# A change to a kernel

A Trainium2 kernel in raw Bass. Each change is traced through the code before it is run; then its result is given, and at the end why.

## The inputs

From the reference program:

~~~python
D_MODEL = 1024
BATCH = 1
SEQ = 1024
DEPTH = 2
BLOCK = 128
A_WIDTH = D_MODEL // 2
A_HEAD_DIM = 64
A_HEADS = A_WIDTH // A_HEAD_DIM
A_KV_HEADS = A_HEADS // 4
WINDOW = 128
B_WIDTH = D_MODEL - A_WIDTH
SSM_GROUP = 16
SSM_GROUPS = B_WIDTH // SSM_GROUP
SSM_STATE = 64
DT_MIN = 0.001
DT_MAX = 0.1
C_WIDTH = D_MODEL
C_HEADS = A_HEADS
C_HEAD_DIM = C_WIDTH // C_HEADS
C_KV_HEADS = C_HEADS // 4
IDX_HEADS = 8
IDX_DIM = 64
TOPK_MAX = 256
NUM_BUCKETS = 32
REL_MAX_DIST = 1024
EPS = 1e-6
NEG_INF = -1e30
EVEN_SPLITS = (A_WIDTH, A_KV_HEADS * A_HEAD_DIM, A_KV_HEADS * A_HEAD_DIM, A_WIDTH, B_WIDTH, B_WIDTH)
ODD_SPLITS = (C_WIDTH, C_KV_HEADS * C_HEAD_DIM, C_KV_HEADS * C_HEAD_DIM, C_WIDTH,
              IDX_HEADS * IDX_DIM, IDX_DIM, IDX_HEADS)
N_EVEN = (DEPTH + 1) // 2
N_ODD = DEPTH // 2
DEPTH_2 = 1
D_PLE = 256
D_MIX = 2 * D_MODEL
D_SSM = D_MIX // 2
D_CONF = D_MIX - D_SSM
SSM_HEAD_DIM = 64
SSM_HEADS = D_SSM // SSM_HEAD_DIM
SSM_GROUPS_2 = 2
CHUNK = 128
def setup_inputs(seed=0):
    out = dict(first_inputs(seed))
    for name, value in second_inputs(seed + 1).items():
        if name != "x":
            out[name + "_2"] = value
    return out
def setup_inputs(seed=0):
    import zlib
    import numpy as np
    out = dict(_drawn_inputs(seed))
    spreads = {}
    factors = {'norm_g': 3.657,
     'ev_q_norm_g': 8.0,
     'ev_k_norm_g': 8.0,
     'ev_sinks': 6.021,
     'ev_ssm_log_dt': 3.846,
     'ev_ssm_a_re': 8.0,
     'ev_ssm_a_im': 3.855,
     'ev_ssm_b_re': 5.034,
     'ev_ssm_b_im': 5.046,
     'ev_ssm_c_re': 5.084,
     'ev_ssm_c_im': 5.119,
     'ev_glu_b': 8.0,
     'od_q_norm_g': 8.0,
     'od_k_norm_g': 8.0}
    for name, (base, spread) in spreads.items():
        noise = np.random.default_rng([zlib.crc32(name.encode()), seed]).standard_normal(out[name].shape)
        drawn = base * np.exp(spread * noise) if base else spread * noise
        out[name] = __import__('jax').numpy.asarray(drawn.astype(out[name].dtype))
    for name, factor in factors.items():
        out[name] = (out[name] * factor).astype(out[name].dtype)
    return out
~~~

## The kernel

This version passes the check below. Parts that the changes do not touch are left out, as marked.

~~~python
import math
import numpy as np
import concourse.bass as bass
from concourse import mybir
F32 = mybir.dt.float32
BF16 = mybir.dt.bfloat16
F32R = mybir.dt.float32r
I32 = mybir.dt.int32
ALU = mybir.AluOpType
ACT = mybir.ActivationFunctionType
AX = mybir.AxisListType
T = 1024
NB = 8
KB = 1024
# ... lines 15 to 38 left out
PANELS = EVEN_P + ODD_P + SEC_P
TWICE = ("eo", "oo", "sc", "pg")
CH_OFF = {}
# ... lines 42 to 49 left out
PANEL_AT = {n: i for i, (n, _, _) in enumerate(PANELS)}
# ... lines 51 to 57 left out
    held, prior = {}, []
    for p, s in enumerate(slot):
        prior.append(held.get(s))
        held[s] = p
# ... lines 62 to 97 left out
    def wait_ge(self, sem, value):
        if sem is not None and self.waited.get(sem.name, 0) < value:
            self.e.wait_ge(sem, value)
            self.waited[sem.name] = value
class Ring:
    def __init__(self, k, name, items, after=None):
        self.k, self.name, self.items, self.n = k, name, items, 0
        self.after, self.holder = after or [None] * len(items), [None] * len(items)
    def take(self, *use):
        i = self.n % len(self.items)
        self.n += 1
        self.k.counted[("slot", self.name) + use] = i
        self.k.counted[("before", self.name) + use] = self.holder[i] or ("first", i)
        self.holder[i] = use
        return self.items[i]
    def __getitem__(self, use):
        return self.items[self.k.known.get(("slot", self.name) + use, 0)]
    def freed(self, *use):
        before = self.k.known.get(("before", self.name) + use, ("first", 0))
        if before[0] == "first":
            event = self.after[before[1]]
            return self.k.at(*event) if event else (None, 0)
        return self.k.at("free", self.name, *before)
# ... lines 121 to 124 left out
        self.sems, self.count, self.newest, self.mine = {}, {}, {}, None
        self.pe, self.act, self.dve = Engine(nc.tensor), Engine(nc.scalar), Engine(nc.vector)
        self.pool, self.sp = Engine(nc.gpsimd), Engine(nc.sync)
# ... lines 128 to 132 left out
        self.XH, self.XL = self.tile(self.X0, [8, 1024], F32R), self.tile(self.X0 + 32 * KB, [8, 1024], F32R)
        o = self.C0
        self.ident = self.tile(o, [128]); o += 512
# ... lines 136 to 141 left out
        self.epsc = self.tile(o, [32]); o += 128
        self.tiny = self.tile(o, [256]); o += 1024
        self.small = self.tile(o, [SM_COLS]); o += (SM_COLS * 4 + 63) // 64 * 64
        self.H0 = o
# ... lines 146 to 151 left out
    def tile(self, off, shape, dt=F32):
        self.nname += 1
        size = 2 if dt == BF16 else 4
        for s in shape:
            size *= s
        assert self.base + off + size <= self.end, (off, size, self.end - self.base)
        h = self.nc.alloc_sbuf_tensor_at(f"m{self.nname}", [128] + list(shape), dt, offset=self.base + off)
        return h[tuple(slice(None) for _ in range(len(shape) + 1))]
# ... lines 160 to 163 left out
    def up(self, name, *key, by=1, also=()):
        first = name if by == 16 else name.split("_")[0]
        kind = KINDS.get(first, first) if by == 16 else f"{self.mine}_{KINDS.get(first, first)}"
        n = self.count[kind] = self.count.get(kind, 0) + by
        for event in (*(((name,) + key,) if key or by == 1 or not also else ()), *also):
            assert event not in self.counted, event
            self.counted[event] = (kind, n)
        self.newest[name] = self.newest[self.mine, "any"] = (kind, n)
        return self.sem(kind), by
    def one(self, name, also=()):
        return self.up(name, "one", len(self.counted), also=also)
    def at(self, *event):
        if event not in self.known and not self.known.get("complete"):
            return None, 0
        name, n = self.known[event]
        return self.sem(name), n
# ... lines 180 to 187 left out
    def bank(self, i, n=1):
        return self.psum[:, i, :] if n == 1 else self.psum[:, i:i + n, :].rearrange("p a b -> p (a b)")
# ... lines 190 to 193 left out
        _, kk, n = CH_OFF[name]
        i = SLOT[PANEL_AT[name]]
        return tuple(x[i][:, 0:kk * n].rearrange("p (k n) -> p k n", k=kk) for x in (self.hi, self.lo))
    def mm(self, out, lhsT, rhs, start, stop):
        return self.nc.tensor.matmul(out, lhsT, rhs, start=start, stop=stop, skip_group_check=True)
    def tr(self, out, in_):
        return self.nc.tensor.transpose(out, in_, self.ident[:, :])
    def mm3(self, out, w, x, first, last):
        (wh, wl), (xh, xl) = w, x
        self.mm(out, wh, xh, first, False)
        self.mm(out, wh, xl, False, False)
        return self.mm(out, wl, xh, False, last)
# ... lines 206 to 208 left out
    o, kk, n = CH_OFF[PANELS[i][0]]
# ... lines 210 to 214 left out
def act_panel(k, i):
    if i is None or i >= len(PANELS):
        return
    _, kk, n = CH_OFF[PANELS[i][0]]
    k.act.wait_ge(*k.at("w_raw", i))
    if PRIOR[i] is not None:
        k.act.wait_ge(*k.at("panel_done", PRIOR[i]))
    k.nc.scalar.activation(k.hi[SLOT[i]][:, 0:kk * n], k.raw[i % 2][:, 0:kk * n], ACT.Copy).then_inc(*k.up("w_hi", i))
# ... lines 223 to 225 left out
    _, kk, n = CH_OFF[PANELS[i][0]]
# ... lines 227 to 232 left out
    _, kk, n = CH_OFF[PANELS[i][0]]
# ... lines 234 to 236 left out
def pe_panel(k, name):
    i = PANEL_AT[name]
    k.pe.wait_ge(*k.at("w_hi", i))
    k.pe.wait_ge(*k.at("w_lo", i))
    return k.panel(name)
def pe_half(k, name, half, out, m=128, X=None):
    wh, wl = pe_panel(k, name)
    xh, xl = X or (k.XH, k.XL)
    nk = wh.shape[1]
    hs = slice(512 * half, 512 * half + 512)
    for kk in range(nk):
        ins = k.mm3(out, (wh[:, kk, 0:m], wl[:, kk, 0:m]), (xh[:, kk, hs], xl[:, kk, hs]), kk == 0, kk == nk - 1)
    return ins
def pe_rows(k, name, b, out, start=True, stop=True, X=None, k0=0):
    wh, wl = pe_panel(k, name)
    xh, xl = X or (k.XH, k.XL)
    nk = wh.shape[1]
    bs = slice(128 * b, 128 * b + 128)
    for kk in range(nk):
        ins = k.mm3(out, (xh[:, k0 + kk, bs], xl[:, k0 + kk, bs]), (wh[:, kk, :], wl[:, kk, :]),
                    start and kk == 0, stop and kk == nk - 1)
    return ins
def after(name, ahead=0):
    i = AFTER.get(PANEL_AT[name])
    return None if i is None else i + ahead
def done(name):
    return ("panel_done", PANEL_AT[name])
def pe_transposes(k, ring, name, row, ready, halves, slices=range(8)):
    for half in halves:
# ... lines 266 to 276 left out
def act_transposes(k, ring, name, scale, halves, free=(), X=None):
    for event in free:
        k.act.wait_ge(*k.at(*event))
    for half in halves:
        hi, _ = (X or halves_of(k))(half)
# ... lines 282 to 286 left out
def dve_transposes(k, ring, name, scale, halves, X=None):
    for half in halves:
# ... lines 289 to 336 left out
    rs = k.tiny[:, 24 * b + 14:24 * b + 16]
    k.pool.wait_ge(*k.at(f"{name}_ve", b))
    k.nc.gpsimd.tensor_tensor(rs[:, 1:2], rs[:, 0:1], k.mhalf[:, 0:1], ALU.pow).then_inc(*k.up(f"{name}_rs", b))
def vector_out(k, stage, x, event, back, name, norm, turn, begin=None):
# ... lines 341 to 388 left out
    scale = k.tiny[:, 24 * b + 15:24 * b + 16]
# ... lines 390 to 395 left out
        PH, X0, Hb = k.PH0, k.X0, k.H0
        n2 = 2 * KB
        O = PH + 24 * KB
# ... lines 399 to 402 left out
        self.sq = [k.tile(PH + (48 + 2 * i) * KB, [512]) for i in range(2)]
        self.gev, self.Y = [k.tile(PH + (56 + 2 * i) * KB, [512]) for i in range(3)], k.tile(PH + 62 * KB, [4, 128])
        self.us = Ring(k, "ev_us", [0, 1, 2, 4, 5, 6])
        self.proj = Ring(k, "ev_proj", [2, 0, 1], [("free", "ev_us", "u", m, half) for m, half in ((2, 0), (2, 1), (3, 1))])
        self.mis = Ring(k, "ev_mis", [3, 4, 5, 6], [("root", 1)] + [("free", "ev_us", "u", m, half) for m, half in ((3, 0), (0, 1), (1, 1))])
# ... lines 408 to 424 left out
        self.QR, self.QI = k.tile(O + 13 * KB + 64, [32, 8]), k.tile(O + 14 * KB + 64, [32, 8])
# ... lines 426 to 448 left out
        self.slots, self.late = self.slots[:25], self.slots[25:]
# ... lines 450 to 454 left out
    def heads(self, half):
        return slice(32 * half, 32 * half + 10)
# ... lines 457 to 477 left out
def tensor_even(k, E):
    pe, nc, at, up = k.pe, k.nc, k.at, k.up
    def u_half(half):
        hs = slice(512 * half, 512 * half + 512)
# ... lines 482 to 498 left out
    for half in range(2):
        u_half(half)
    for i, (src, so, o, n) in enumerate(E.pieces):
        bank = k.bank(E.mis.take("strip", i))
# ... lines 503 to 507 left out
        bank = k.bank(E.mis.take("WN", n))
# ... lines 509 to 514 left out
        bank = k.bank(E.mis.take("K", n))
# ... lines 516 to 527 left out
        for wt, bank in ((E.WT, b1), (E.WS, b2)):
# ... lines 529 to 533 left out
        bank = k.bank(E.mis.take("Y", n))
# ... lines 535 to 544 left out
        n, part = ssm_turn(s)
# ... lines 546 to 561 left out
        banks = [k.bank(E.mis.take("rq", m, half)) for half in range(2)]
        for half in range(2):
            pe.wait_ge(*E.mis.freed("rq", m, half))
        pe.wait_ge(*at("qk_factors"))
        for half in range(2):
# ... lines 567 to 572 left out
        bank = k.bank(ring.take("g", m, half))
# ... lines 574 to 577 left out
        bank = k.bank(E.mis.take("VT", half))
# ... lines 579 to 583 left out
    late = None
    for s, (kind, m, half) in enumerate(E.slots):
# ... lines 586 to 596 left out
        late = (kind, m, half) if kind in ("q", "kk", "v") else None
# ... lines 598 to 606 left out
    def s1(b, p):
        nk, k0 = E.band(b)
        banks = [k.bank(E.S.take(b, p, h)) for h in range(2)]
# ... lines 610 to 613 left out
        for i in range(2):
            for h in range(2):
                hl = slice(64 * h, 64 * h + 64)
                ins = k.mm(banks[h][:, 256 * i:256 * i + nk], E.QT[hl, 2 * p + i, 128 * b:128 * b + 128], E.KT[hl, k0:k0 + nk], i == 0, True)
        ins.then_inc(*up("swa_S", b, p))
    def s2(b, p):
        nk, k0 = E.band(b)
# ... lines 621 to 628 left out
    def s3(b, p):
        nk, k0 = E.band(b)
        bank = k.bank(E.OB.take(b, p))
# ... lines 632 to 636 left out
        for c in range(nk // 128):
            for h in range(2):
                hl = slice(64 * h, 64 * h + 64)
# ... lines 640 to 642 left out
    def glu(what, m, half):
        wh, wl = pe_panel(k, f"glu{m}")
        hs, col = slice(512 * half, 512 * half + 512), 128 if what == "gate" else 0
        ring = E.glu if what == "gate" else E.GB
        bank = k.bank(ring.take(what, m, half))
# ... lines 648 to 681 left out
        bank = 4 * h + b % 4
# ... lines 683 to 687 left out
    V = k.nc.vector
# ... lines 689 to 699 left out
    V = k.nc.vector
# ... lines 701 to 706 left out
def vector_even(k, E):
    dve, nc, at, up, last = k.dve, k.nc, k.at, k.up, k.last
    V = nc.vector
    def low(half, dt):
        hs = slice(512 * half, 512 * half + 512)
# ... lines 712 to 725 left out
    def u_in(m, half):
        hs = slice(512 * half, 512 * half + 512)
# ... lines 728 to 759 left out
    hs = U1
# ... lines 761 to 844 left out
        bank = k.bank(E.mis[("Y", n)])
# ... lines 846 to 853 left out
        n, part = ssm_turn(s)
# ... lines 855 to 862 left out
    def norm(m):
        for half in range(2):
            hs = slice(512 * half, 512 * half + 512)
            dve.wait_ge(*at("qk_spread", m))
            if m < 4:
                dve.wait_ge(*at("q_raw", m, half))
                V.tensor_tensor(E.QT[:, m, hs], E.QT[:, m, hs], k.bank(E.mis[("rq", m, half)]), ALU.mult).then_inc(
                    *up("q_norm", m, half, also=[("free", "ev_mis", "rq", m, half)]))
            else:
                dve.wait_ge(*at("k_raw", half))
                dve.wait_ge(*at("qk_gains"))
                V.scalar_tensor_tensor(E.KT[:, hs], E.KT[:, hs], E.gains, k.bank(E.mis[("rq", m, half)]), ALU.mult, ALU.mult).then_inc(
                    *up("k_norm", half, also=[("free", "ev_mis", "rq", m, half)]))
# ... lines 876 to 886 left out
    for s, (kind, m, half) in enumerate(E.slots):
# ... lines 888 to 894 left out
        if s == 11:
            dve.wait_ge(*at("qk_ms", "kk", 0))
            for t in range(2):
                hs = E.heads(t)
# ... lines 899 to 904 left out
    def s1(b, p):
        nk, k0 = E.band(b)
# ... lines 907 to 914 left out
        for j, (h, i) in enumerate(E.four):
            V.tensor_tensor_reduce(out=Lv[:, j], in0=k.bank(E.S[(b, p, h)])[:, 256 * i:256 * i + nk], in1=E.BIA[:, 4 * h + 2 * p + i, 256 - nk:256],
                                   scale=-1.0, scalar=3e38, op0=ALU.add, op1=ALU.min, accum_out=sb[:, j:j + 1]).then_inc(
# ... lines 918 to 923 left out
    def s1b(b, p):
        Lv, sb = E.logits(E.L[(b, p)], b), E.smr[E.units.index((b, p)) % 3]
        rs, es, di = sb[:, 4:8], sb[:, 8:12], sb[:, 12:16]
# ... lines 927 to 939 left out
    def late_gate(m, half):
        o, _ = E.gate_at(m, half)
# ... lines 942 to 1002 left out
def scalar_even(k, E):
    act, nc, at, up, last = k.act, k.nc, k.at, k.up, k.last
    A = nc.scalar
# ... lines 1006 to 1008 left out
        A.activation(o, o, ACT.Square, accum_out=k.tiny[:, 8 * b:8 * b + 1]).then_inc(*up("hn_sq", b))
# ... lines 1010 to 1029 left out
    A.activation(E.mg, E.aj, ACT.Tanh, scale=0.5).then_inc(*up("s5_exp", 1))
# ... lines 1031 to 1057 left out
        A.activation(E.TC, E.TS, ACT.Sin, scale=0.5).then_inc(*up("s5_sine", n, 0))
# ... lines 1059 to 1062 left out
        A.activation(E.TC, E.TC, ACT.Identity, scale=-2.0, bias=1.0).then_inc(*up("s5_sine", n, 3, also=[("s5_TC", n)]))
# ... lines 1064 to 1079 left out
        n, part = ssm_turn(s)
# ... lines 1081 to 1085 left out
    def gate(m, half):
        o, _ = E.gate_at(m, half)
# ... lines 1088 to 1100 left out
    for s, (kind, m, half) in enumerate(E.slots):
# ... lines 1102 to 1144 left out
    def s1(b, p):
        i = E.units.index((b, p))
        Lv, sb = E.logits(E.L[(b, p)], b), E.smr[i % 3]
        nm, rs, es = sb[:, 0:4], sb[:, 4:8], sb[:, 8:12]
# ... lines 1149 to 1176 left out
    for i in range(n + 3):
        if i < n:
            s1(*E.units[i])
        if E.late_gate(i - 1):
            _, m, half = E.late_gate(i - 1)
# ... lines 1182 to 1237 left out
    G, up = k.nc.gpsimd, k.up
# ... lines 1239 to 1257 left out
def pool_even(k, E):
    pool, nc, at, up, last = k.pool, k.nc, k.at, k.up, k.last
# ... lines 1260 to 1307 left out
    for s, (kind, m, half) in enumerate(E.slots):
        n, part = ssm_turn(s)
# ... lines 1310 to 1328 left out
    for half in range(2):
        hs = slice(512 * half, 512 * half + 512)
# ... lines 1331 to 1346 left out
def sync_even(k, E):
    sp, nc, at, up = k.sp, k.nc, k.at, k.up
# ... lines 1349 to 1413 left out
    def gate_out(m, half):
        hs = slice(512 * half, 512 * half + 512)
# ... lines 1416 to 1431 left out
    for s, (kind, m, half) in enumerate(E.slots):
        n, part = ssm_turn(s)
# ... lines 1434 to 1452 left out
    for _, m, half in E.slots[23:]:
        gate_out(m, half)
    for m in range(4):
        for half in range(2):
# ... lines 1457 to 1460 left out
    for i in range(len(E.units) + 3):
        if E.late_gate(i):
            _, m, half = E.late_gate(i)
# ... lines 1464 to 1467 left out
        for half in range(2):
            sp.wait_ge(*at("g_out", m, half))
    for t in range(2):
        sp.wait_ge(*at("att_lo", t))
        for m in range(4):
            hs = slice(512 * t, 512 * t + 512)
# ... lines 1474 to 1493 left out
class Odd:
    def __init__(self, k, E):
        PH, H0, X0 = k.PH0, k.H0, k.X0
# ... lines 1497 to 1500 left out
        O = PH + 48 * KB + 8960
        self.sq = [k.tile(O + 2 * KB * i, [512]) for i in range(2)]
        self.mo = {b: sum(128 * (c + 1) for c in range(2, b)) for b in range(2, 9)}
        self.QI, self.KI = k.tile(H0, [4, 1024]), k.tile(H0 + 16 * KB, [1024])
# ... lines 1505 to 1510 left out
        self.WI = k.tiny[:, 128:192].rearrange("p (b n) -> p b n", b=8)
        self.by_dve, self.by_act = [6, 4, 3, 2], [7, 5]
        self.col = {b: i for i, b in enumerate((6, 4, 3, 2, 7, 5))}
        self.CNT, self.FEW, self.NEED = k.tiny[:, 64:70], k.tiny[:, 70:76], k.tiny[:, 108:114]
        self.TB, self.UB = k.tiny[:, 96:102].bitcast(I32), k.tiny[:, 102:108].bitcast(I32)
        self.ULP, self.BIG = k.tiny[:, 114:116], k.tiny[:, 116:118]
        self.EQ, self.PS = k.tile(H0, [1024]), k.tile(H0 + 4 * KB, [1024])
# ... lines 1518 to 1539 stand in the diff
        self.pts = [k.tile(X0, [4, 4, 128]), k.tile(X0 + 8 * KB, [8, 4, 128])]
        self.gts = [k.tile(X0 + (24 + 4 * i) * KB, [1024]) for i in range(2)]
        self.MH, self.ML = k.tile(PH, [8, 1024], F32R), k.tile(X0 + 32 * KB, [8, 1024], F32R)
        self.smr = [k.tiny[:, 128 + 8 * i:136 + 8 * i] for i in range(3)]
        self.sums, self.recs = ([k.tiny[:, o + 4 * i:o + 4 * i + 4] for i in range(2)] for o in (152, 160))
        self.pairs = [4, 6]
        self.ptb = Ring(k, "od_ptb", [0, 1, 2], [("free", "od_proj", "og", *use) for use in ((7, 1), (6, 1), (7, 0))])
        self.units = [(n, b) for n in range(8) for b in range(8)]
        self.emb = [k.tile(PH + (48 + 4 * q) * KB, [1024]) for q in range(3)]
    def chunks(self, b):
# ... lines 1550 to 1556 stand in the diff
    def __init__(self, items, **parts):
        self.items, self.at, self.parts = items, 0, parts
    def __call__(self, n):
        for kind, *key in self.items[self.at:self.at + n]:
            if kind in self.parts:
                self.parts[kind](*key)
        self.at += n
def before(unit, n, per=8):
    i = per * unit[0] + unit[1] - n
    return (i // per, i % per) if i >= 0 else None
def tensor_odd(k, O):
    pe, nc, at, up = k.pe, k.nc, k.at, k.up
    for half in range(2):
# ... lines 1570 to 1573 left out
        for m in range(4):
            bank = k.bank(O.proj.take("qi", m, half))
            pe.wait_ge(*O.proj.freed("qi", m, half))
            pe_half(k, f"qi{m}", half, bank).then_inc(*up("qi_ps", m, half, also=[done(f"qi{m}")] if half else ()))
    for half in range(2):
# ... lines 1579 to 1659 stand in the diff
        bank = O.pairs[b % 2]
        for c, e in O.chunks(b):
            ins = k.mm(k.bank(bank + c // 512)[:, 0:e - c], O.QT[:, n, 128 * b:128 * b + 128], O.KT[:, n // 4, c:e], True, True)
        ins.then_inc(*up("od_S", n, b))
    def s2(n, b):
# ... lines 1665 to 1673 left out
    def s3(n, Q):
        bank = k.bank(O.ptb.take("rec", n, Q))
        pe.wait_ge(*O.ptb.freed("rec", n, Q))
        pe.wait_ge(*at("od_rec", n, Q))
        for i in range(4):
            ins = k.mm(bank[:, 128 * i:128 * i + 128], O.recs[Q][:, i:i + 1].to_broadcast([128, 128]), k.ident, True, True)
        ins.then_inc(*up("od_rec_ps", n, Q))
        for b in range(4 * Q, 4 * Q + 4):
            for j0 in range(0, b + 1, 4):
                pe.wait_ge(*at("od_PT", n, b, j0))
        pe.wait_ge(*at("ov", 7))
        if (n, Q) == (0, 0):
            pe.wait_ge(*at("head_ms", 0))
        else:
            pe.wait_ge(*at("od_g", *before((n, Q), 1, 2)))
        kv, last = n // 4, 4 * Q + 3
        for j in range(last + 1):
            q0 = max(0, j - 4 * Q)
            ins = k.mm(k.bank(3)[:, 128 * q0:512], O.VN[:, j, 128 * kv:128 * kv + 128],
                       O.pts[Q][:, j, q0:4, :].rearrange("p q s -> p (q s)"), j == 0, j == last)
# ... lines 1694 to 1711 left out
def vector_odd(k, O):
    dve, nc, at, up, last = k.dve, k.nc, k.at, k.up, k.last
    V = nc.vector
    dve_transposes(k, O.x1, "on_t", k.sm("g_od"), (1,))
    dve.wait_ge(*at("small"))
    k.marks(dve, "even")
    V.tensor_scalar(O.qg, k.sm("qg_od"), 128 ** -0.5, None, ALU.mult).then_inc(*up("qg"))
# ... lines 1719 to 1729 stand in the diff
                dve.wait_ge(*at("wi"))
                V.tensor_scalar(sc[:, c:e], rb, wv, None, ALU.mult).then_inc(*event)
# ... lines 1732 to 1738 stand in the diff
    TB, UB, CNT = O.TB, O.UB, O.CNT
    TF, UF = TB.bitcast(F32), UB.bitcast(F32)
    mine, its = slice(0, 4), slice(4, 6)
    V.memset(O.FEW[:, mine], 256.0).then_inc(*up("few", 0))
    for b in O.by_act:
        V.memset(O.FEW[:, O.col[b]:O.col[b] + 1], 511.0 - 128 * (b + 1)).then_inc(*up("few", b))
    def count(i, b, how=ALU.is_ge):
        if i == 0 and b == O.by_dve[0]:
            dve.wait_ge(*last("score"))
            dve.wait_ge(*at("score_ps", 2, 7, 0))
        if i:
            dve.wait_ge(*last("bits"))
        c = O.col[b]
        V.tensor_scalar(O.JK[b], O.SC[b], TF[:, c:c + 1] if i else 0.0, None, how, ALU.add, accum_out=CNT[:, c:c + 1]).then_inc(*up("count", i, b))
    def own(i, b):
        if b in O.by_dve:
            count(i, b)
    def bits(i):
        dve.wait_ge(*last("count"))
        dve.wait_ge(*last("few"))
        for b in O.by_act:
            dve.wait_ge(*at("signs", i, b))
        if i == 0:
            V.tensor_tensor(UB, CNT, O.FEW, ALU.is_lt).then_inc(*up("bits", i, 0))
            dve.wait_ge(*last("bits"))
            V.tensor_scalar(TB, UB, -1.0, None, ALU.mult).then_inc(*up("bits", i, 1))
            dve.wait_ge(*last("bits"))
            V.tensor_scalar(UB[:, mine], CNT[:, mine], 0.0, 2.0 ** 30, ALU.mult, ALU.add).then_inc(*up("bits", i, 2))
            V.tensor_scalar(UB[:, its], CNT[:, its], 0.0, -2.0 ** 30, ALU.mult, ALU.add).then_inc(*up("bits", i, 3))
        else:
            V.tensor_tensor(UB, CNT, O.FEW, ALU.is_lt).then_inc(*up("bits", i, 0))
# ... lines 1770 to 1772 left out
                V.tensor_scalar(UB, UB, 2.0 ** bit, 2.0 ** (bit - 1), ALU.mult, ALU.add).then_inc(*up("bits", i, 1))
        dve.wait_ge(*last("bits"))
        V.tensor_tensor(TB, TB, UB, ALU.bitwise_xor).then_inc(*up("bits", i, "new"))
    def settle():
        big, ulp, th = O.BIG, O.ULP, TF[:, its]
        dve.wait_ge(*last("bits"))
        V.tensor_scalar(ulp, th, -1.0, None, ALU.mult).then_inc(*up("bits", 32, 0))
        dve.wait_ge(*last("bits"))
        V.tensor_tensor(UF[:, its], th, ulp, ALU.max).then_inc(*up("bits", 32, 1))
# ... lines 1782 to 1789 left out
        dve.wait_ge(*last("bits"))
        for b in O.by_act:
            c = O.col[b]
            V.tensor_scalar(O.JK[b], O.SC[b], UF[:, c:c + 1], None, ALU.is_ge, ALU.add, accum_out=CNT[:, c:c + 1]).then_inc(*up("count", "up", b))
        dve.wait_ge(*last("count"))
        V.tensor_scalar(big, CNT[:, its], 256.0, None, ALU.is_ge).then_inc(*up("bits", 32, 6))
        dve.wait_ge(*last("bits"))
        V.tensor_tensor(ulp, ulp, big, ALU.mult).then_inc(*up("bits", 32, 7))
        dve.wait_ge(*last("bits"))
        V.tensor_tensor(th, th, ulp, ALU.add).then_inc(*up("bits", 32, 8))
        for b in O.by_dve + O.by_act:
            count(33, b, ALU.is_gt)
        dve.wait_ge(*last("count"))
        V.tensor_scalar(O.NEED, CNT, -1.0, 256.0, ALU.mult, ALU.add).then_inc(*up("bits", 33))
    def pick(b, part):
        n = 128 * (b + 1)
        c = O.col[b]
        th, nd, eq, ps = TF[:, c:c + 1], O.NEED[:, c:c + 1], O.EQ[:, 0:n], O.PS[:, 0:n]
        if part == 0:
            dve.wait_ge(*last("bits"))
            dve.wait_ge(*last("pick"))
            V.tensor_scalar(eq, O.SC[b], th, None, ALU.is_equal).then_inc(*up("pick", b, 0))
            dve.wait_ge(*last("pick"))
            V.tensor_tensor_scan(ps, k.ones[:, 0:1].to_broadcast([128, n]), eq, 0.0, ALU.mult, ALU.add).then_inc(*up("pick", b, 1))
            return
        dve.wait_ge(*last("pick"))
        V.scalar_tensor_tensor(ps, ps, nd, eq, ALU.is_le, ALU.mult).then_inc(*up("pick", b, 2))
        dve.wait_ge(*last("pick"))
# ... lines 1818 to 1851 stand in the diff
        three = before((n, b), 3)
        if three:
            dve.wait_ge(*at("od_P_turned", *three))
        if b >= 2:
# ... lines 1856 to 1865 left out
    def s1b(n, Q):
        dve.wait_ge(*at("od_exp", n, 4 * Q + 3))
        V.reciprocal(O.recs[Q], O.sums[Q]).then_inc(*up("od_rec", n, Q))
# ... lines 1869 to 1908 left out
def scalar_odd(k, O):
# ... lines 1910 to 1913 left out
    for half in range(2):
        if half:
            act_transposes(k, O.x1, "on_t", k.sm("g_od"), (1,))
        for m in range(4):
            act.wait_ge(*at("qi_ps", m, half))
            A.activation(O.QI[:, m, 512 * half:512 * half + 512], k.bank(O.proj[("qi", m, half)]), ACT.Copy).then_inc(
# ... lines 1920 to 1924 left out
    for half in range(2):
        hs = slice(512 * half, 512 * half + 512)
        bank = k.bank(O.proj[("ki", half)])
        act.wait_ge(*at("ki_ps", half))
        A.activation(O.KI[0:64, hs], bank[0:64], ACT.Copy).then_inc(*up("ki", half))
        A.activation(O.WIT[64:72, hs], bank[64:72], ACT.Copy, scale=8 ** -0.5).then_inc(
            *up("wi_t", half, also=[("free", "od_proj", "ki", half)]))
# ... lines 1932 to 1948 stand in the diff
            return
        if i == 0:
            act.wait_ge(*at("score", b))
        else:
# ... lines 1953 to 1976 stand in the diff
        for half in range(2):
            step(O.deal[2 * m + half])
            head(m, half, ("oq", m, half))
        act_panel(k, PANEL_AT[f"oq{m}"] + 4)
    for m in range(8):
# ... lines 1982 to 1991 stand in the diff
            A.activation(O.gev[m % 2][:, 512 * half:512 * half + 512], k.bank(O.proj[("og", m, half)]), ACT.Silu).then_inc(
                *up("og", m, half, also=[("free", "od_proj", "og", m, half)]))
        act_panel(k, PANEL_AT[f"og{m}"] + 4)
    def s1(n, b):
# ... lines 1996 to 1998 left out
        A.activation(p, p, ACT.Exp, bias=sm[:, 0:1], scale=-1.0, accum_out=O.sums[b // 4][:, b % 4:b % 4 + 1]).then_inc(*up("od_exp", n, b))
    def s2(n, b):
# ... lines 2001 to 2006 left out
        A.activation(O.pts[b // 4][:, 0:nj, b % 4, :], k.bank(O.ptb[("PT", n, b, 0)])[:, 0:128 * nj].rearrange("p (j q) -> p j q", j=nj), ACT.Copy).then_inc(
# ... lines 2008 to 2053 left out
def sync_odd(k, O):
# ... lines 2055 to 2058 left out
    for half in range(2):
        hs = slice(512 * half, 512 * half + 512)
        sp.wait_ge(*at("ki", half))
        S.dma_start(O.KI[64:128, hs], O.KI[0:64, hs]).then_inc(*up(f"ki_up{half}", by=16, also=[("ki_up", half)]))
# ... lines 2063 to 2065 left out
        sp_panel(k, PANEL_AT[name] + 6)
    for m in range(8):
        sp_panel(k, PANEL_AT[f"oq{m}"] + 6)
    sp.wait_ge(*at("score", 2))
    def load_strip(n):
# ... lines 2071 to 2077 stand in the diff
        S.dma_start(O.strips[n % 2], bass.AP(d["turned"].tensor, n * 128 * STRIP_B + 127, [[STRIP_B - 1, 128], [1, 1024]])).then_inc(
            *up(f"od_strip{n % 2}", by=16, also=[("od_strip", n)]))
    def load_gate(n):
        if n >= 2:
            for Q in range(2):
# ... lines 2083 to 2115 left out
class Second:
    def __init__(self, k, O):
        PH, H0, X0 = k.PH0, k.H0, k.X0
# ... lines 2119 to 2140 left out
        self.ZS = [k.tile(H0 + 24 * KB + 2 * KB * i, [512]) for i in range(2)]
# ... lines 2142 to 2153 left out
        self.sq = [k.tile(Q0 + o * KB, [1024]) for o in (8, 20)]
# ... lines 2155 to 2185 left out
    def bank(self, h, b):
        return self.proj if b < 4 else self.mis
# ... lines 2188 to 2233 left out
def tensor_second(k, B):
# ... lines 2235 to 2237 left out
    late = Late()
# ... lines 2239 to 2402 left out
def vector_second(k, B):
# ... lines 2404 to 2440 left out
    late = Late()
# ... lines 2442 to 2472 left out
    def pre(c, g):
        i = (2 * c + g) % 2
        e, hs = B.E[i], slice(8 * g, 8 * g + 8)
# ... lines 2476 to 2489 left out
    def post(c, g):
        i = (2 * c + g) % 2
        e, y, zs = B.E[i], B.YB[i], B.ZS[i]
# ... lines 2493 to 2598 left out
    rs = k.tiny[:, 24 * 7 + 15:24 * 7 + 16]
# ... lines 2600 to 2603 left out
def scalar_second(k, B):
    act, nc, at, up, last = k.act, k.nc, k.at, k.up, k.last
    A = nc.scalar
    late = Late()
# ... lines 2608 to 2660 left out
    for what, i, half in B.groups:
        if (what, i, half) == ("gate", 0, 1):
            act_transposes(k, B.x1, "xs", None, (1,))
        hs = slice(512 * half, 512 * half + 512)
# ... lines 2665 to 2724 left out
    def ahead(c, g):
# ... lines 2726 to 2842 left out
def pool_second(k, B):
# ... lines 2844 to 2862 left out
    def pre(c, g):
        i, hs = (2 * c + g) % 2, slice(8 * g, 8 * g + 8)
# ... lines 2865 to 2873 left out
    def post(c, g):
# ... lines 2875 to 2878 left out
        ss, rs = k.tiny[:, 240 + 2 * g:241 + 2 * g], k.tiny[:, 241 + 2 * g:242 + 2 * g]
# ... lines 2880 to 2918 left out
def sync_second(k, B, out):
# ... lines 2920 to 2991 left out
    def parts(q):
# ... lines 2993 to 3186 left out
def kernel(**inputs):
# ... lines 3188 to 3192 left out
    for c in (draft, nc):
        d = drams(c, list(SHAPES))
        both.append((c, d, c.dram_tensor("out_0_dram", (1024, 1024), F32, kind="ExternalOutput").ap()))
# ... lines 3196 to 3198 left out
~~~

## The check

Each version is built for the chip and then run in the instruction-level simulator with its race detector on. The run must end, and the outputs must be finite and agree with the reference within bounds. A version can fail by a data race, a semaphore race, a deadlock, NaN or inf, wrong values, a read of memory that it has not written, or a refusal by the build. The simulator fills memory that was never written with NaN and refuses most reads of bytes that still belong to an earlier tile. The race detector takes semaphore waits and drains, with what follows from them, as order. Queue order serves between TensorE's matmuls and transposes, except in the row-tile case below; on another engine it does not order a compute instruction's write after an earlier compute instruction's read, whatever the distance. It also counts as data races, when nothing orders them, two engines on one PSUM bank and 32-partition quadrant, reads included; two matmuls from different row tiles of one tiling mode into one bank and quadrant; and two Pool instructions in which different Q7 cores both read or both write the same 16 partitions, the cores being counted from each operand's start partition. A wait on an engine's compute instruction covers its earlier compute instructions. Most reads of SBUF or PSUM bytes last written under another tensor's name are refused, padding included.

## Change 1, to the kernel above

~~~diff
--- before.py
+++ after.py
@@ -1518,22 +1518,34 @@
         at = {6: 0, 4: 1792, 3: 3072, 7: 4096, 5: 6144}
         self.JK = {b: k.tile(H0 + o, [128 * (b + 1)], BF16) for b, o in at.items()}
         self.JK[2] = k.tile(O + 7 * KB, [384], BF16)
-        self.rs = k.tile(H0 + 8 * KB, [1024])
+        self.rs = k.tile(H0 + 8 * KB, [512])
         self.gev = [k.tile(H0 + (12 + 4 * i) * KB, [1024]) for i in range(2)]
         self.qg, self.ZS = k.tiny[:, 80:81], k.tiny[:, 192:211]
         self.x0 = Ring(k, "od_x0", [0, 1, 2, 3], [("h1", 0, b) for b in range(4, 8)])
         self.x1 = Ring(k, "od_x1", [4, 5, 6, 7], [("h1", 1, b) for b in range(4, 8)])
         self.proj = Ring(k, "od_proj", [0, 1, 2], [("free", "od_x0", "on_t", 0, 4 + i) for i in range(3)])
-        self.held = ((3, ("free", "od_x0", "on_t", 0, 7)), (4, ("free", "od_x1", "on_t", 1, 4)))
-        self.mis = Ring(k, "od_mis", [5, 6, 7], [("free", "od_x1", "on_t", 1, 5 + i) for i in range(3)])
-        self.rel = Ring(k, "od_rel", [k.tile(H0 + 20 * KB + 2 * KB * i, [512]) for i in range(2)])
+        self.held = (3, ("free", "od_x0", "on_t", 0, 7))
+        self.mis = Ring(k, "od_mis", [4, 5, 6, 7], [("free", "od_x1", "on_t", 1, 4 + i) for i in range(4)])
+        self.rel = Ring(k, "od_rel", [k.tile(o, [512]) for o in (H0 + 20 * KB, H0 + 22 * KB, PH + 28 * KB, PH + 30 * KB)])
         self.order = [7, 6, 5, 4, 3, 2]
-        self.chain = [("score", b, h) for b in self.order for h in range(8)]
+        self.twos = [(b, i, c, e) for b in self.order for i in range(4) for c, e in self.chunks(b)]
+        self.ahead, n = 3, 3
+        steps = [("ok", m, half) for m in range(2) for half in range(2) for _ in range(8)] + [("ov", b) for b in range(8) for _ in range(8)]
+        self.beside, self.over = [], {}
+        for p in range(len(self.twos)):
+            self.beside.append(1 if n < 32 else 2)
+            for j in range(n, n + self.beside[-1]):
+                if j % 8 == 7:
+                    self.over[p] = steps[j]
+            n += self.beside[-1]
+        self.left = [steps[j] for j in range(n, len(steps)) if j % 8 == 7]
+        self.chain = []
         for i in range(32):
             self.chain += [("count", i, b) for b in self.by_dve + self.by_act] + [("bits", i)]
-        done = [min(32, (29 * (u + 1)) // 20) for u in range(32)]
-        self.deal = [7 * (b - a) for a, b in zip([0] + done, done)]
-        self.norms = [(n, half) for n in (8, 0, 1, 2, 3, 4, 5, 6, 7, 9) for half in range(2)]
+        self.lead = [6] * (len(self.left) - 1) + [35 - 6 * (len(self.left) - 1)]
+        done = [min(32, 5 + (3 * (u + 1)) // 2) for u in range(32)]
+        self.deal = [7 * (b - a) for a, b in zip([5] + done, done)]
+        self.norms = [8, 0, 1, 2, 3, 4, 5, 6, 7, 9]
         self.bms = [k.tile(H0 + 4 * KB * i, [1024]) for i in range(2)]
         self.strips = [k.tile(H0 + o * KB, [1024]) for o in (20, 8)]
         self.pr = [k.tile(H0 + o * KB, [1024]) for o in (16, 24, 28)]
@@ -1550,7 +1562,9 @@
         n = 128 * (b + 1)
         return [(c, min(n, c + 512)) for c in range(0, n, 512)]
     def norms_after(self, u):
-        return self.norms[2 * (u - 4):2 * (u - 4) + 2] if u >= 4 else []
+        return self.norms[u - 4:u - 3] if u >= 4 else []
+    def heads(self, half):
+        return slice(32 * half, 32 * half + 10)
     def row(self, n):
         return self.QT[:, n] if n < 8 else self.KT[:, n - 8]
 class Walk:
@@ -1579,81 +1593,102 @@
         bank = k.bank(O.proj.take("ki", half))
         pe.wait_ge(*O.proj.freed("ki", half))
         pe_half(k, "ki", half, bank[0:72], 72).then_inc(*up("ki_ps", half, also=[done("ki")] if half else ()))
-    bank = k.bank(O.proj.take("wi"))
-    pe.wait_ge(*O.proj.freed("wi"))
+    def sum_square(n):
+        pe.wait_ge(*at("zs"))
+        pe.wait_ge(*at(*O.held[1]))
+        for half in range(2):
+            pe.wait_ge(*at("head_sq", n, half))
+            ins = k.mm(k.bank(O.held[0])[O.heads(half)], O.ZS[:, 9 - n:19 - n], O.sq[half], n == 8, n == 7)
+        ins.then_inc(*up("head_ss", n))
+    def keys_values():
+        for m in range(2):
+            for half in range(2):
+                hs = slice(512 * half, 512 * half + 512)
+                bank = k.bank(O.proj.take("ok", m, half))
+                pe.wait_ge(*O.proj.freed("ok", m, half))
+                wh, wl = pe_panel(k, f"ok{m}")
+                for kk in range(8):
+                    ins = k.mm3(bank, (wh[:, kk, :], wl[:, kk, :]), (k.XH[:, kk, hs], k.XL[:, kk, hs]), kk == 0, kk == 7)
+                    if kk < 7:
+                        yield
+                ins.then_inc(*up("head_ps", 8 + m, half, also=[done(f"ok{m}")] if half else ()))
+                if (m, half) == (1, 0):
+                    sum_square(8)
+                yield
+        for b in range(8):
+            bs = slice(128 * b, 128 * b + 128)
+            bank = k.bank(O.proj.take("ov", b))[:, 0:256]
+            pe.wait_ge(*O.proj.freed("ov", b))
+            for i in range(2):
+                wh, wl = pe_panel(k, f"ov{i}")
+                for kk in range(4):
+                    j = 4 * i + kk
+                    ins = k.mm3(bank, (k.XH[:, j, bs], k.XL[:, j, bs]), (wh[:, kk, :], wl[:, kk, :]), j == 0, j == 7)
+                    if j < 7:
+                        yield
+            ins.then_inc(*up("ov_ps", b, also=[done("ov0"), done("ov1")] if b == 7 else ()))
+            if b == 0:
+                sum_square(9)
+            yield
+    steps = keys_values()
+    for _ in range(O.ahead):
+        next(steps)
+    bank = k.bank(O.mis.take("wi"))
+    pe.wait_ge(*O.mis.freed("wi"))
     for half in range(2):
         pe.wait_ge(*at("wi_t", half))
     for b in range(8):
         ins = k.mm(bank[:, 8 * b:8 * b + 8], O.WIT[64:72, 128 * b:128 * b + 128], k.ident[64:72, 64:72], b == 0, True)
     ins.then_inc(*up("wi_ps"))
-    def score(b, h):
-        hl = slice(64 * (h % 2), 64 * (h % 2) + 64)
-        for c, e in O.chunks(b):
-            bank = k.bank(O.mis.take("score", b, h, c))
-            pe.wait_ge(*O.mis.freed("score", b, h, c))
-            pe.wait_ge(*at("qi", h // 2, b // 4))
-            for half in range((e - 1) // 512 + 1):
-                pe.wait_ge(*at("ki", half))
-                pe.wait_ge(*at("ki_up", half))
-            k.mm(bank[:, 0:e - c], O.QI[hl, h // 2, 128 * b:128 * b + 128], O.KI[hl, c:e], True, True).then_inc(*up("score_ps", b, h, c))
-    step = Walk(O.chain, score=score)
-    step(8)
-    def sum_square(n, half):
-        bank, free = O.held[half]
-        pe.wait_ge(*at("head_sq", n, half))
-        pe.wait_ge(*at("zs"))
-        pe.wait_ge(*at(*free))
-        k.mm(k.bank(bank)[0:10], O.ZS[:, 9 - n:19 - n], O.sq[half], n == 8, n == 7).then_inc(*up("head_ss", n, half))
+    for p, (b, i, c, e) in enumerate(O.twos):
+        pe.wait_ge(*at("qi", i, b // 4))
+        for half in range((e - 1) // 512 + 1):
+            pe.wait_ge(*at("ki", half))
+            pe.wait_ge(*at("ki_up", half))
+        banks = [k.bank(O.mis.take("score", b, 2 * i + j, c)) for j in range(2)]
+        for j in range(2):
+            pe.wait_ge(*O.mis.freed("score", b, 2 * i + j, c))
+        for j in range(2):
+            hl = slice(64 * j, 64 * j + 64)
+            k.mm(banks[j][:, 0:e - c], O.QI[hl, i, 128 * b:128 * b + 128], O.KI[hl, c:e], True, True).then_inc(*up("score_ps", b, 2 * i + j, c))
+        for _ in range(O.beside[p]):
+            next(steps)
+    for _ in steps:
+        pass
     late = None
-    for m in range(2):
-        for half in range(2):
-            bank = k.bank(O.proj.take("ok", m, half))
-            pe.wait_ge(*O.proj.freed("ok", m, half))
-            pe_half(k, f"ok{m}", half, bank).then_inc(*up("head_ps", 8 + m, half, also=[done(f"ok{m}")] if half else ()))
-            if late:
-                sum_square(*late)
-            late = (8 + m, half)
-            step(6)
-    for b in range(8):
-        bank = k.bank(O.proj.take("ov", b))
-        pe.wait_ge(*O.proj.freed("ov", b))
-        pe_rows(k, "ov0", b, bank[:, 0:256], stop=False)
-        pe_rows(k, "ov1", b, bank[:, 0:256], start=False, k0=4).then_inc(*up("ov_ps", b, also=[done("ov0"), done("ov1")] if b == 7 else ()))
-        if late:
-            sum_square(*late)
-        late = None
-        step(2)
     for m in range(8):
         for half in range(2):
             bank = k.bank(O.proj.take("oq", m, half))
             pe.wait_ge(*O.proj.freed("oq", m, half))
             pe_half(k, f"oq{m}", half, bank).then_inc(*up("head_ps", m, half, also=[done(f"oq{m}")] if half else ()))
-            if late:
-                sum_square(*late)
-            late = (m, half)
-    def norm(n, half):
-        bank = k.bank(O.mis.take("norm", n, half))
-        pe.wait_ge(*O.mis.freed("norm", n, half))
-        pe.wait_ge(*at("head_rt", half))
-        nc.tensor.matmul(bank, k.ident[0:10, n:n + 1].to_broadcast([10, 128]), O.rs[0:10, 512 * half:512 * half + 512],
-                         start=True, stop=True).then_inc(*up("head_norm", n, half))
+            if late is not None and half == 0:
+                sum_square(late)
+        late = m
+    def norm(n):
+        banks = [k.bank(O.mis.take("norm", n, half)) for half in range(2)]
+        for half in range(2):
+            pe.wait_ge(*O.mis.freed("norm", n, half))
+        pe.wait_ge(*at("head_rt"))
+        for half in range(2):
+            hs = O.heads(half)
+            ins = k.mm(banks[half], k.ident[hs, hs.start + n:hs.start + n + 1].to_broadcast([10, 128]), O.rs[hs], True, True)
+        ins.then_inc(*up("head_norm", n))
     for m in range(8):
         for half in range(2):
             bank = k.bank(O.proj.take("og", m, half))
             pe.wait_ge(*O.proj.freed("og", m, half))
             pe_half(k, f"og{m}", half, bank).then_inc(*up("og_ps", m, half, also=[done(f"og{m}")] if half else ()))
-            if late:
-                sum_square(*late)
+            if late is not None:
+                sum_square(late)
             late = None
             for head in O.norms_after(2 * m + half):
-                norm(*head)
+                norm(head)
     def s1(n, b):
         two = before((n, b), 2)
         if two:
             pe.wait_ge(*at("od_L", *two))
         else:
-            pe.wait_ge(*at("head_ms", 1))
-            pe.wait_ge(*at("head", *O.norms[-1]))
+            pe.wait_ge(*at("head", O.norms[-1], 1))
         pe.wait_ge(*at("head", n, b // 4))
         for half in range(b // 4 + 1):
             pe.wait_ge(*at("head", 8 + n // 4, half))
@@ -1719,11 +1754,10 @@
     V.memset(O.ZS, 0.0).then_inc(*up("zs", 0))
     dve.wait_ge(*last("zs"))
     V.memset(O.ZS[:, 9:10], 1.0).then_inc(*up("zs"))
-    def score(b, h):
+    for b, i, c, e in O.twos:
         sc, n = O.SC[b], 128 * (b + 1)
-        wv = O.WI[:, b, h:h + 1]
-        for c, e in O.chunks(b):
-            rb = O.rel[("score", b, h, c)][:, 0:e - c]
+        for h in (2 * i, 2 * i + 1):
+            rb, wv = O.rel[("score", b, h, c)][:, 0:e - c], O.WI[:, b, h:h + 1]
             dve.wait_ge(*at("rel", b, h, c))
             event = up("score", b, h, c, also=[("free", "od_rel", "score", b, h, c)])
             if h == 0:
@@ -1732,7 +1766,7 @@
             else:
                 dve.wait_ge(*at("score", b, h - 1, c))
                 V.scalar_tensor_tensor(sc[:, c:e], rb, wv, sc[:, c:e], ALU.mult, ALU.add).then_inc(*event)
-        if h == 7:
+        if (i, e) == (3, n):
             dve.wait_ge(*last("score"))
             dve.wait_ge(*at("causal"))
             V.tensor_tensor(sc[:, n - 128:n], sc[:, n - 128:n], O.TN, ALU.add).then_inc(*up("score", b))
@@ -1818,34 +1852,30 @@
         V.scalar_tensor_tensor(ps, O.SC[b], th, ps, ALU.is_gt, ALU.add).then_inc(*up("pick", b, 3))
         dve.wait_ge(*last("pick"))
         V.tensor_scalar(O.MK[:, O.mo[b]:O.mo[b] + n], ps, 1.0, -NEG, ALU.subtract, ALU.mult).then_inc(*up("pick", b, 4, also=[("keep", b)]))
-    step = Walk(O.chain, score=score, count=own, bits=bits)
-    step(8)
-    for i in range(4):
-        step(6)
-    for b in range(8):
-        step(2)
+    step = Walk(O.chain, count=own, bits=bits)
+    step(sum(O.lead))
     def norm(n, half):
         gain = O.qg if n < 8 else k.sm("kg_od")
         dve.wait_ge(*at("qg"))
         q = O.row(n)[:, 512 * half:512 * half + 512]
         dve.wait_ge(*at("head_raw", n, half))
-        dve.wait_ge(*at("head_norm", n, half))
+        dve.wait_ge(*at("head_norm", n))
         V.scalar_tensor_tensor(q, q, gain, k.bank(O.mis[("norm", n, half)]), ALU.mult, ALU.mult).then_inc(
             *up("head", n, half, also=[("free", "od_mis", "norm", n, half)]))
     for u in range(32):
         step(O.deal[u])
         if u == 18:
             for half in range(2):
-                rs = O.rs[0:10, 512 * half:512 * half + 512]
                 dve.wait_ge(*at("head_ms", half))
-                V.reciprocal(rs, rs).then_inc(*up("head_rt", half))
-        for head in O.norms_after(u - 16):
-            norm(*head)
-        if u == 22:
+            V.reciprocal(O.rs[0:42], O.rs[0:42]).then_inc(*up("head_rt"))
+        for n in O.norms_after(u - 16):
+            for half in range(2):
+                norm(n, half)
+        if u == 18:
             settle()
-        if 23 <= u < 29:
+        if 19 <= u < 25:
             for part in range(2):
-                pick(u - 21, part)
+                pick(u - 17, part)
     def s1(n, b):
         nk, i = 128 * (b + 1), 8 * n + b
         p, sm = O.pr[i % 3][:, 0:nk], O.smr[i % 3]
@@ -1932,17 +1962,8 @@
     act_panel(k, PANEL_AT["ki"] + 4)
     k.marks(act, "even")
     act.wait_ge(*at("wi_ps"))
-    A.activation(O.WI, k.bank(O.proj[("wi",)])[:, 0:64].rearrange("p (b n) -> p b n", b=8), ACT.Copy).then_inc(
-        *up("wi", also=[("free", "od_proj", "wi")]))
-    def score(b, h):
-        for c, e in O.chunks(b):
-            rb = O.rel.take("score", b, h, c)[:, 0:e - c]
-            act.wait_ge(*O.rel.freed("score", b, h, c))
-            act.wait_ge(*at("score_ps", b, h, c))
-            A.activation(rb, k.bank(O.mis[("score", b, h, c)])[:, 0:e - c], ACT.Relu, scale=0.125 * 2.0 ** 90).then_inc(
-                *up("rel", b, h, c, also=[("free", "od_mis", "score", b, h, c)]))
-    step = Walk(O.chain, score=score)
-    step(8)
+    A.activation(O.WI, k.bank(O.mis[("wi",)])[:, 0:64].rearrange("p (b n) -> p b n", b=8), ACT.Copy).then_inc(
+        *up("wi", also=[("free", "od_mis", "wi")]))
     act.wait_ge(*at("on_t_ps", 1, 7))
     def signs(i, b):
         if b not in O.by_act:
@@ -1953,24 +1974,39 @@
             act.wait_ge(*at("bits", i - 1, "new"))
         c = O.col[b]
         A.activation(O.JK[b], O.SC[b], ACT.Sign, bias=O.TB.bitcast(F32)[:, c:c + 1] if i else 0.0, accum_out=O.CNT[:, c:c + 1]).then_inc(*up("signs", i, b))
-    step.parts["count"] = signs
     def head(n, half, use):
         bank = k.bank(O.proj[use])
         act.wait_ge(*at("head_ps", n, half))
         if n != 8:
-            act.wait_ge(*at("head_ss", {9: 8, 0: 9}.get(n, n - 1), half))
+            act.wait_ge(*at("head_ss", {9: 8, 0: 9}.get(n, n - 1)))
         A.activation(O.sq[half], bank, ACT.Square).then_inc(*up("head_sq", n, half))
+        if n == 7:
+            act.wait_ge(*at("score", 2))
         A.activation(O.row(n)[:, 512 * half:512 * half + 512], bank, ACT.Copy).then_inc(
             *up("head_raw", n, half, also=[("free", "od_proj", *use)]))
-    for m in range(2):
-        for half in range(2):
-            step(6)
+    def key_value(what, *key):
+        if what == "ok":
+            m, half = key
             head(8 + m, half, ("ok", m, half))
-        act_panel(k, PANEL_AT[f"ok{m}"] + 4)
-    for b in range(8):
+            if half:
+                act_panel(k, PANEL_AT[f"ok{m}"] + 4)
+            return
+        b, = key
         act.wait_ge(*at("ov_ps", b))
         A.activation(O.VN[:, b, :], k.bank(O.proj[("ov", b)])[:, 0:256], ACT.Copy).then_inc(*up("ov", b, also=[("free", "od_proj", "ov", b)]))
-        step(2)
+    for p, (b, i, c, e) in enumerate(O.twos):
+        for h in (2 * i, 2 * i + 1):
+            rb = O.rel.take("score", b, h, c)[:, 0:e - c]
+            act.wait_ge(*O.rel.freed("score", b, h, c))
+            act.wait_ge(*at("score_ps", b, h, c))
+            A.activation(rb, k.bank(O.mis[("score", b, h, c)])[:, 0:e - c], ACT.Relu, scale=0.125 * 2.0 ** 90).then_inc(
+                *up("rel", b, h, c, also=[("free", "od_mis", "score", b, h, c)]))
+        if p - 1 in O.over:
+            key_value(*O.over[p - 1])
+    step = Walk(O.chain, count=signs)
+    for n, use in zip(O.lead, O.left):
+        step(n)
+        key_value(*use)
     act_panel(k, PANEL_AT["ov0"] + 4)
     act_panel(k, PANEL_AT["ov1"] + 4)
     for m in range(8):
@@ -1982,10 +2018,10 @@
         for half in range(2):
             step(O.deal[16 + 2 * m + half])
             if (m, half) == (0, 0):
+                act.wait_ge(*at("head_ss", 7))
                 for t in range(2):
-                    act.wait_ge(*at("head_ss", 7, t))
-                    A.activation(O.rs[0:10, 512 * t:512 * t + 512], k.bank(O.held[t][0])[0:10], ACT.Sqrt, bias=k.epsc[0:10, 0:1], scale=1.0 / 128).then_inc(
-                        *up("head_ms", t))
+                    hs = O.heads(t)
+                    A.activation(O.rs[hs], k.bank(O.held[0])[hs], ACT.Sqrt, bias=k.epsc[hs, 0:1], scale=1.0 / 128).then_inc(*up("head_ms", t))
             act.wait_ge(*at("og_ps", m, half))
             if m >= 2:
                 act.wait_ge(*at("og_out", m - 2))
@@ -2071,7 +2107,7 @@
         if n == 0:
             sp.wait_ge(*at("turned", 7))
         elif n == 1:
-            sp.wait_ge(*at("head_norm", *O.norms[-1]))
+            sp.wait_ge(*at("head_norm", O.norms[-1]))
         else:
             sp.wait_ge(*at("od_bm", n - 2, 7))
             sp.wait_ge(*at("od_L", n - 2, 1))
~~~

### Trace

1. The diff, in order.
 - `Odd.__init__`: `rs` shrinks to [512]; `held` becomes bank 3 only; `mis` gains bank 4; `rel` has four tiles, two at PH+28 and PH+30 KB; `twos`, `beside`, `over`, `left`, `lead` and `deal` are new; `norms` lists heads only; `heads(half)` is added.
 - `tensor_odd`: ok/ov become a generator run between paired scores; `wi` moves to `mis`; `sum_square(n)` and `norm(n)` handle both halves.
 - `vector_odd`: scores walk `twos`; the reciprocal takes `O.rs[0:42]`; settle and pick come earlier.
 - `scalar_odd`: score order, `key_value`, the `score 2` wait for head 7, and the Sqrt into `O.rs[hs]`.
 - `sync_odd`: strip 1 waits on `head_norm` of the last head.

2. Do the generator counts close? `chunks` gives two chunks for b=7,6,5,4 and one for b=3,2, so `twos` has 4·(8+2)=40 entries. `steps` has 32+64=96 entries. Starting at n=3, positions p=0..28 take one step each and reach 32. The other 11 take two each and reach 54. `left` holds j=55,63,71,79,87,95, six uses. `lead` is five 6s and a 5, sum 35, which is five iterations of six counts plus bits. `deal` starts from 5, and at u=17 `done` is 5+27=32. `settle` at u=18 therefore follows every bit. Picks run at u=19..24 with b=2..7. These close.

3. Can PE and ACT block each other?
 - Step j=7 falls at p=4, j=15 at p=12, j=23 at p=20, j=31 at p=28, j=39 at p=32. ACT runs each use after the scores of the next p.
 - PE at p=20 enters `sum_square(8)` and waits for `head_sq` (8,1). ACT issues that after p=13's scores, which PE has already issued.
 - ACT's `head(9,0)` at p=21 waits for `head_ss` 8, issued by PE at p=20.
 - `sum_square(9)` at p=32 needs `head_sq` (9,1), which ACT does after p=29.
 - Query heads: PE issues oq(1,0), then `sum_square(0)`. ACT squares (0,1) first and then head(1,0) waits for `head_ss` 0. Head 7 is summed after og(0,0), before ACT's `at("head_ss", 7)` and its og(0,0) evacuation.
 No cycle appears in these lines.

4. PSUM banks. `wi` takes bank 4. The first score pair takes 5 and 6, the next 7 and 4, where `freed` waits for the `wi` copy. The two scores of a pair use row tiles 0 and 64 but distinct banks, and reuse of a bank waits for ACT's `("free", "od_mis", ...)`. In bank 3 the two sums go to partitions 0:10 and 32:42, different quadrants, so by the Trainium skill's PSUM page one half's `start` at n==8 does not clear the other's bits. Both matmuls contract over all 128 rows. The norm matmuls use row tiles 0 and 32 into separate ring banks, and `ident[hs, hs.start + n]` selects the diagonal of that block. Bank 3 is reused by `s3` on `head_ms` 0 alone. Is the second half's Sqrt read covered? PE already waited for `head_rt` in `norm`, and DVE waited for both `head_ms` events before producing it, so the order follows.

5. `rel` tiles at PH+28/30 KB. The allocation of QT is in left-out lines. The added `if n == 7: act.wait_ge(*at("score", 2))` fits QT[:, 7] lying there. That wait covers the DVE reads of `rel`, since `score 2` is the last score event. Reuse within the ring of four waits on DVE's `free` events. Whether other tiles occupy those bytes before scoring is not visible; no fault is shown.

6. `O.rs` writers. The Sqrt loop is
 `hs = O.heads(t)` and `A.activation(O.rs[hs], k.bank(O.held[0])[hs], ACT.Sqrt, ...)`.
 With `slice(32 * half, 32 * half + 10)`, trip t=0 writes partitions 0..9 and trip t=1 writes 32..41, 512 words each. The bias `k.epsc[hs]` and the PSUM input start at partitions 0 and 32 too, so the operands are legal. Bank 3 rows 0..9 and 32..41 have been written by `sum_square`, so these reads are good.

7. `O.rs` readers. At u=18 DVE waits for `head_ms` 0 and 1, then runs
 `V.reciprocal(O.rs[0:42], O.rs[0:42])`.
 This reads partitions 0..41. Who writes partitions 10..31 under `rs`? The Sqrt does not. The replaced code wrote and read only `O.rs[0:10]`, so it never needed those rows, and the diff adds no memset of `rs`. The only printed `rs` writes are the two Sqrt slices and this reciprocal itself.

8. What do those rows hold? `rs` is at H0+8 KB and spans 2 KB. `self.QI = k.tile(H0, [4, 1024])` spans H0 to H0+16 KB, and `rs` covers the first 2 KB of QI's m=2 row. ACT's qi copies fill it on all 128 partitions for m=2. The JK tiles in H0 do not rewrite it: 6 occupies 0..1792, 4 occupies 1792..3072, 3 occupies 3072..4096, 7 occupies 4096..6144 and 5 occupies 6144..7680, all below 8192. `strips[1]` shares H0+8 KB but is first loaded for n=1, after `head_norm` of the last head, which is later than the reciprocal. Thus rows 10..31 hold bytes last written as QI. `k.tile` makes a new named tensor on each call, so QI and `rs` are different names.

9. Would unused results excuse it? The norm matmuls read only `O.rs[hs]`, so garbage in rows 10..31 never reaches an output. The check nevertheless refuses the read itself. The operand is one instruction over partitions 0..41, with no mask to skip the gap.

10. Remaining uses. WAR from QI to `rs` is ordered: ACT waited for every `score_ps` before its Sqrt. `head_norm` is emitted once for both halves, after `head_rt`, and strip 1's load waits on the last of them, so PE has finished reading `rs`. Od_S into banks 4 to 7 begins after `head` (9,1), whose DVE read covers the last norm bank. No other fault is established.

11. Forecast. Scheduling, banks and ring reuse hold in the printed lines. The reciprocal over 42 partitions reads 22 partitions of `rs` that were last written as QI. It occurs on every schedule, at u=18. A left-out initialisation of `rs` would be the only escape, and the earlier use gave no reason for one. The likely first failure is a refused read of another tile's bytes.

Verdict before the run: it reads memory that it has not written, or goes out of bounds (chance of passing: 6 in 100).

### Result

The version read memory that it had not written, or went out of bounds.

~~~text
RuntimeError: Attempt to read data for sbuf tensor m130_178 (id: 135) accessed memory that's potentially conflicting with
  - m113_161 (line 158, 
~~~

## Trying a fix

Steps 7 to 9 found it: `m130_178` is likely `rs`, `m113_161` likely `QI`; id 135 is the tensor read, line 158 that of the other tensor. The message is cut. Only the two written slices may be inverted, with `norm` waiting for both.

~~~diff
--- before.py
+++ after.py
@@ -1669,5 +1669,6 @@
         for half in range(2):
             pe.wait_ge(*O.mis.freed("norm", n, half))
-        pe.wait_ge(*at("head_rt"))
+        for half in range(2):
+            pe.wait_ge(*at("head_rt", half))
         for half in range(2):
             hs = O.heads(half)
@@ -1868,5 +1869,7 @@
             for half in range(2):
                 dve.wait_ge(*at("head_ms", half))
-            V.reciprocal(O.rs[0:42], O.rs[0:42]).then_inc(*up("head_rt"))
+            for half in range(2):
+                rs = O.rs[O.heads(half)]
+                V.reciprocal(rs, rs).then_inc(*up("head_rt", half))
         for n in O.norms_after(u - 16):
             for half in range(2):
~~~

Each reciprocal now reads exactly the ten partitions that one Sqrt wrote, so rows 10 to 31 stay untouched. Both start at legal partitions, 0 and 32, after both `head_ms` waits. The tensor engine waits for both `head_rt` events, which also keeps the order for bank 3 and strip 1. There is no new space. The main risk is a fault later in the run that the refused read hid, in the `rel` tiles or left-out uses of the banks. Chance of passing: 78 in 100.

The patched version passed the check.

The run confirms that the refused read is gone and that no later fault stops the simulated run; the patched version was not run on a chip. The only read that the patch removes is that of rows 10 to 31 of `rs`, so `m130_178` is `rs`. That `m113_161` is `QI` is inferred from the printed offsets in step 8, since other tiles are allocated in left-out lines. The patch cures the fault by removing the read, and gives up the single reciprocal. "Only the two written slices may be inverted" is too strict: giving rows 10 to 31 of `rs` a writer first would also serve.

## Why change 1 failed

The check's text gives the rule: most reads of SBUF or PSUM bytes last written under another tensor's name are refused, padding included, whether or not the result is used. Before the change, Sqrt and reciprocal both took `O.rs[0:10]` of the same half, so each row read had been written under `rs`. By the code, a chip would not be harmed by the wider read (not run): the norm matmuls take only `O.rs[hs]`, so the reciprocals of stale rows reach no output.

The trace in hindsight. Steps 6 to 9 decided it and hold. The recount agrees: 40 entries in `twos`, 54 steps consumed, six left, `lead` summing to 35, `JK` ending at 7680 bytes. Step 1 is wrong to call `deal` new: the replaced code already had `self.deal`, and the change only computes it differently. Nothing later rested on that. Step 5 rested on left-out lines for the place of `QT`, and step 11 left open an unseen initialisation of `rs`; the refusal, gone once only that read was removed, settles the latter. The patched version keeps the schedule, banks and rings of steps 2 to 5, so the doubts raised there caused no failure in the simulator.

To carry over. When per-half rows move to separate 32-partition quadrants and one instruction spans both, check that every partition in the gap was last written under that tensor's name, even if no later instruction uses the result.
